# A change to a kernel

A Trainium2 kernel in raw Bass. Each change is traced through the code before it is run; then its result is given, and at the end why.

## The inputs

From the reference program:

~~~python
D_MODEL = 1024
BATCH = 1
SEQ = 256
DEPTH = 1
CHUNK = 64
Q_BLOCK = 128
A_HEADS = 8
A_HEAD_DIM = D_MODEL // 16
A_WIDTH = A_HEADS * A_HEAD_DIM
POOL_WINDOWS = (2, 4, 8, 16)
POOL_GROUPS = len(POOL_WINDOWS)
POOL_WIDTH = D_MODEL // 4
POOL_GROUP_DIM = POOL_WIDTH // POOL_GROUPS
CONV_WIDTH = D_MODEL // 4
CONV_K = 3
N_BRANCH = 3
MIX_WIDTH = A_WIDTH + POOL_WIDTH + CONV_WIDTH
D_FF = 4 * D_MODEL
RMS_EPS = 1e-6
NEG_INF = -1e30
IN_COLS = 3 * A_WIDTH + A_HEADS + POOL_WIDTH + 3 * CONV_WIDTH + N_BRANCH * D_MODEL
MIX_WIDTH_2 = D_MODEL
HEAD_DIM = 64
A_WIDTH_2 = D_MODEL // 4
B_WIDTH = D_MODEL // 2
C_WIDTH = D_MODEL // 4
A_HEADS_2 = A_WIDTH_2 // HEAD_DIM
B_HEADS = B_WIDTH // HEAD_DIM
C_GROUPS = C_WIDTH // HEAD_DIM
IN_COLS_2 = 2 * A_WIDTH_2 + 3 * B_WIDTH + 2 * C_WIDTH
CHUNK_2 = 128
MOBA_BLOCK = 256
MOBA_TOPK = 3
Q_BLK = 64
CONV_WIDTH_2 = 31
MEM_LEN = 256
X_HEADS = 4
X_HEAD_DIM = D_MODEL // X_HEADS
D_FF_2 = 4 * D_MODEL
EPS = 1e-6
def setup_inputs(seed=0):
    out = dict(first_inputs(seed))
    for name, value in second_inputs(seed + 1).items():
        if name != "x":
            out[name + "_2"] = value
    return out
def setup_inputs(seed=0):
    import zlib
    import numpy as np
    out = dict(_drawn_inputs(seed))
    spreads = {}
    factors = {'g_mix_post': 2.904,
     'g_ff_pre': 2.889,
     'g_ff_post': 3.222,
     'b_f': 64.0,
     'pool_scale': 2.904,
     'gate_ln_g_2': 14.076,
     'gate_ln_b_2': 35.165,
     'b_s_2': 25.903,
     'b_dw_2': 3.026,
     'conv_gn_b_2': 20.365,
     'conv_gn_g_2': 4.137,
     'post_ffn_g_2': 2.732}
    for name, (base, spread) in spreads.items():
        noise = np.random.default_rng([zlib.crc32(name.encode()), seed]).standard_normal(out[name].shape)
        drawn = base * np.exp(spread * noise) if base else spread * noise
        out[name] = __import__('jax').numpy.asarray(drawn.astype(out[name].dtype))
    for name, factor in factors.items():
        out[name] = (out[name] * factor).astype(out[name].dtype)
    return out
~~~

## The kernel

This version passes the check below. Parts that the changes do not touch are left out, as marked.

~~~python
from contextlib import ExitStack
import numpy as np
import concourse.bass as bass
import concourse.mybir as mybir
from concourse.alu_op_type import AluOpType as ALU
F32 = mybir.dt.float32
F32R = mybir.dt.float32r
ACT = mybir.ActivationFunctionType
AX = mybir.AxisListType
P = 128
D = 1024
S = 256
NT = S // P
KD = D // P
UK = 2
# ... lines 16 to 35 left out
W_DW, W_CONV, C_POOL, C_BDW, C_GNG, C_GNB, C_LNG, C_LNB = (COL_AT[n] for n in (
# ... lines 37 to 104 left out
def as_f32(ap):
    return ap.bitcast(F32)
# ... lines 107 to 112 left out
        self.sem, self.base = sem, base
    def at(self, n):
        return self.sem, self.base + n
# ... lines 116 to 122 left out
class Turn:
    NAMES = ("norm_squares", "norm_rstd", "normed", "turned", "turned_hi", "turned_lo", "norm_made")
    def __init__(self, shared, scaled_first, halves=(1, 1), made=0):
# ... lines 126 to 129 left out
        self.turned = shared.stage("turned", KD // 2)
        self.hi = shared.stage("turned_hi", KD)
        self.lo = shared.stage("turned_lo", KD)
        self.made = shared.stage("norm_made", made)
# ... lines 134 to 148 left out
class FeedForward:
    NAMES = ("hidden_out", "hidden_taken", "hidden_squared", "hidden_hi", "hidden_made")
    def __init__(self, shared, u0):
# ... lines 152 to 155 left out
        self.hi = shared.stage("hidden_hi", 2 * FF_STEPS)
        self.made = shared.stage("hidden_made", FF_STEPS)
class Attention:
    NAMES = ("scores", "logits_read", "logit_max", "exp", "exp_recip", "prob", "prob_turned", "probT",
             "attended", "attended_hi", "attended_br")
    def __init__(self, shared):
        (self.scores, self.logits, self.max, self.exp, self.recip, self.prob, self.turned, self.probT, self.out,
         self.br_hi, self.br) = (shared.stage(name, 4) for name in self.NAMES)
class Signals:
    def __init__(self, new):
# ... lines 166 to 178 left out
        self.ident_ok, self.upper_ok, self.mask_ok, self.dist_ok, self.consts_ok, self.wsT_ok, self.pad_zero = (
            new("ident_ok"), new("upper_f32_ok"), new("mask_ok"), new("dist_ok"), new("consts_ok"), new("wsT_ok"),
# ... lines 181 to 186 left out
        self.ff1t, self.in2t = Turn(turns, True, halves=(1, 2), made=KD), Turn(turns, True)
# ... lines 188 to 219 left out
        self.gate_shift, self.ws_sums, self.gate_rows = new("gate_shift"), new("w_s_row_sums"), new("gate_rows")
# ... lines 221 to 229 left out
class Memory:
    def __init__(self, nc, ctx):
# ... lines 232 to 234 left out
        self.hi = sb("hi_ring", [RING, UK, UN], F32R)
        self.lo = sb("lo_ring", [RING, UK, UN], F32R)
        with nc.sbuf_tensor("ada_ring", [P, 2, UK, UN], F32) as ada_raw, nc.sbuf_tensor("ada_acc", [P, 4, UN], F32) as acc:
# ... lines 238 to 241 left out
        with nc.sbuf_tensor("h_f32", [P, KD, S], F32) as h_f32:
            self.h_f32 = h_f32[:, :, :]
        self.mem_k_lo = sb("mem_k_lo", [KD, S], F32R)
        self.h_both = sb("h_hi_lo", [KD, 2, S], F32R)
        self.h_hi, self.h_lo = self.h_both[:, :, 0, :], self.h_both[:, :, 1, :]
        self.br_hi = sb("branch_hi", [KD, S], F32R)
        self.br_lo = sb("branch_lo", [KD, S], F32R)
        with nc.sbuf_tensor("mem_k", [P, KD, S], F32) as mem_k:
# ... lines 250 to 264 left out
        self.ones = sb("ones", [P])
# ... lines 266 to 270 left out
        self.adacol = sb("ada_cols", [32])
# ... lines 272 to 286 left out
        self.ws_T = sb("w_s_T", [4, P])
        self.bs_row = sb("b_s_rows", [2, P])
        self.banks = ctx.enter_context(nc.psum_tensor("bank", [P, 8, UN], F32))
        self.bank = [self.banks[:, b, :] for b in range(8)]
# ... lines 291 to 309 left out
        self.hid = self.h_f32[:, 0:4]
# ... lines 311 to 325 left out
    def chunk_ps(self, k):
        return self.bank[4 + k // 2][:, (k % 2) * S:(k % 2) * S + S]
# ... lines 328 to 337 left out
        self.engine, self.sem, self.n = engine, sem, 0
# ... lines 339 to 382 left out
        load(u)
        for a in range(ADA_FIRST, ADA_UNITS):
            if ada_at(a) == u + 1:
                load_ada(a)
    for tt in range(NT):
        for n in range(2):
            cs = slice(n * UN, n * UN + UN)
            sp.wait_ge(*s.post_ff2.x.at(2 * tt + n + 1))
            sp.dma_start(out[0][tt * P:tt * P + P, cs], m.x[:, tt, cs]).then_inc(s.out_done, DMA)
    sp.wait_ge(s.out_done, 2 * NT * DMA)
def act_program(nc, t, m, s):
    act = nc.scalar
    own = Own(act, s.act_own)
    bank, cols, stat, mix, gates = m.bank, m.cols, m.stat, m.mix, m.gates
    def hi(u):
        if u >= UNITS:
            return
        act.wait_ge(s.raw_in[m.slot(u)], (u // RING + 1) * DMA)
        if u >= RING:
            act.wait_ge(s.used, u - (RING - 1))
        act.copy(m.hi[:, m.slot(u)], m.raw[:, m.slot(u)]).then_inc(s.hi_done, 1)
    def after(u):
        hi(u + RING)
    def square_sum(turn, tt, src, junk=m.junk):
        act.activation(junk, src[:, tt, :], ACT.Square, accum_out=stat[:, tt:tt + 1]).then_inc(turn.squares.sem, 1)
        act.wait_ge(*turn.squares.at(tt + 1))
    def scale_rows(turn, tt, src, dst):
        act.wait_ge(*turn.rstd.at(tt + 1))
        act.activation(dst[:, tt, :], src[:, tt, :], ACT.Copy,
                       scale=stat[:, 4 + tt:5 + tt]).then_inc(turn.normed.sem, 1)
    def gain_hi(turn, gain, dst, pairs=range(KD // 2), ps=m.chunk_ps, single=None):
        for b in pairs:
            act.wait_ge(*turn.turned.at(b + 1))
            for k in (2 * b, 2 * b + 1):
# ... lines 417 to 426 stand in the diff
            for k in (2 * b, 2 * b + 1):
                own.then(act.activation(m.h_f32[:, k, :], src(k), ACT.Identity, bias=shift[:, k:k + 1],
                                        scale=gain[:, k:k + 1]))
                act.copy(m.h_hi[:, k, :], m.h_f32[:, k, :]).then_inc(turn.hi.sem, 1)
    def take_half(u_end, b, dst, sem):
        act.wait_ge(s.used, u_end)
        act.copy(dst, bank[b][:, :]).then_inc(sem, 1)
    def take_hi(u_end, b0, dst, sem):
        act.wait_ge(s.used, u_end)
        for i in range(2):
            act.copy(pair(dst, 2 * i), bank[b0 + i][:, :]).then_inc(sem, 1)
    def take_values(u_end, b0, n):
        act.wait_ge(s.used, u_end)
        for i in range(2):
            act.copy(m.mem_v[:, i, n * UN:n * UN + UN], bank[b0 + i][:, :]).then_inc(s.mem_values, 1)
    def load_row(dst, name, sem, c0=0):
        act.dma_start(dst, t[name][0:1, c0:c0 + D].broadcast_to([P, D])).then_inc(sem, DMA)
    def post_square(post, n, tt, b):
        i = 20 + 2 * tt + n
        act.activation(m.junk[:, tt * UN:tt * UN + UN], bank[b][:, :], ACT.Square,
                       accum_out=stat[:, i:i + 1]).then_inc(post.squares.sem, 1)
        act.wait_ge(*post.squares.at(post.nth(n, tt)))
    def post_squares(post, n, banks, u_end):
        act.wait_ge(s.used, u_end)
        for tt in range(NT):
            post_square(post, n, tt, banks[tt])
    def exponentials(a, g, soft):
        act.wait_ge(*a.max.at(g + 1))
        _, negmx, rsum = m.pair_stats(g)
        for e, tt, c0, c1 in parts():
            i = 2 * e + tt
            ins = act.activation(soft[:, e, c0:c1], soft[:, e, c0:c1], ACT.Exp, bias=negmx[:, i:i + 1], scale=0.125,
                                 accum_out=rsum[:, i:i + 1])
        ins.then_inc(a.exp.sem, 1)
    def normalize(a, g, soft):
        act.wait_ge(*a.recip.at(g + 1))
        _, _, rsum = m.pair_stats(g)
        for e, tt, c0, c1 in parts():
            i = 2 * e + tt
            ins = act.activation(soft[:, e, c0:c1], soft[:, e, c0:c1], ACT.Copy, scale=rsum[:, i:i + 1])
        ins.then_inc(a.prob.sem, 1)
    def take_both(a, g, b, turned):
        act.wait_ge(*a.turned.at(g + 1))
        act.copy(turned, m.banks[:, b:b + 2, 0:384]).then_inc(a.probT.sem, 1)
    def attended_hi(a, g, b, tile, n=1):
        act.wait_ge(*a.out.at(g + 1))
        act.copy(m.br_hi[:, tile:tile + n].rearrange("p a s -> p (a s)"), bank[b][:, 0:n * S]).then_inc(a.br_hi.sem, 1)
# ... lines 474 to 479 left out
    for tt in range(NT):
        scale_rows(s.xm, tt, m.x, m.norm)
    for b in (1, 2, 3):
        act.wait_ge(*s.xm.turned.at(b + 1))
        act.copy(pair(m.h_f32, 2 * b), bank[4 + b][:, :]).then_inc(s.x_turned, 1)
    hi(0)
    def affine_quarter(q):
# ... lines 487 to 489 left out
        affine_hi(s.xm, m.adacol[:, 8:16], m.adacol[:, 0:8], (q,), (lambda k: m.h_f32[:, k, :]) if q else m.chunk_ps)
    affine_quarter(0)
    for q in range(RING - 1):
        u = RING * q
        if q == 0:
            hi(u + 1)
        hi(u + 2)
        act.wait_ge(s.used, u + 1)
        act.copy(m.v_more[q - 1] if q else m.v_tok[:, 0, :], bank[4][:, :]).then_inc(s.v_part, 1)
        hi(u + 3)
        hi(u + 4)
        hi(u + 5)
# ... lines 502 to 510 left out
    act.activation(m.tmp16[:, 0, :], m.tmp16[:, 1, :], ACT.Ln, bias=1.0).then_inc(s.fl_ln, 1)
# ... lines 512 to 516 left out
        for g, at in enumerate(ATT1_AT):
# ... lines 518 to 530 left out
    for c in range(6):
        for j in range(RING):
# ... lines 533 to 542 left out
            if 4 <= i < 4 + TAPS3:
                k = i - 4
                act.wait_ge(s.conv_in, 1)
                for tile in range(2):
                    at = W_CONV + 2 * k + tile
                    ins = act.activation(m.conv_taps[k][:, tile, :], m.pad_u[:, tile, k:k + S], ACT.Copy,
                                         scale=cols[:, at:at + 1])
                ins.then_inc(s.conv_tap, 1)
            if i == 13:
                act.wait_ge(s.mixers_ps, 1)
                act.wait_ge(s.conv_ok, 1)
                act.activation(m.br_hi[:, 4, :], bank[7][:, 0:S], ACT.Copy, scale=cols[:, C_POOL:C_POOL + 1])
                act.activation(m.br_hi[:, 5, :], bank[7][:, S:2 * S], ACT.Copy,
                               scale=cols[:, C_POOL + 1:C_POOL + 2]).then_inc(s.mixers_hi, 1)
                act.copy(m.br_hi[:, 6:8, :], m.conv_y1).then_inc(s.mixers_hi, 1)
# ... lines 558 to 562 left out
    def merged_hi(n):
        for i in range(2):
            act.wait_ge(s.merged_turned, 2 * n + i + 1)
            act.copy(two(m.h_hi, 4 * n + 2 * i), m.merged_ps(n, i)).then_inc(s.merged_hi, 1)
    for j in range(2 * RING):
        after(BRANCH + j)
        if j < NT:
            if j == 0:
                act.wait_ge(s.mem_in, DMA)
                act.wait_ge(*s.att1.scores.at(4))
            square_sum(s.mem, j, m.mem, m.kT[:, :, :].rearrange("p a s -> p (a s)"))
        elif j < 2 * NT:
            scale_rows(s.mem, j - NT, m.mem, m.mem)
        if j == RING + 1:
            merged_hi(0)
    for j in range(RING):
        if j == 1:
            merged_hi(1)
        if j == RING - 1:
            post_squares(s.post1, 0, OUT_BANKS[0], OUT + RING)
        after(OUT + j)
        if j in (1, 2):
            gain_hi(s.mem, cols[:, G_MEM:G_MEM + KD], m.memT_hi, range(2 * j - 2, 2 * j))
    act.wait_ge(*s.post1.ahead.at(1))
    post_square(s.post1, 1, 0, OUT_BANKS[1][0])
    after(OUT + RING)
    after(OUT + RING + 1)
    act.wait_ge(s.ff_cols, 2)
    act.wait_ge(*s.post1.x.at(1))
    square_sum(s.ff1t, 0, m.x)
    act.wait_ge(s.used, OUT + 2 * RING)
    post_square(s.post1, 1, 1, OUT_BANKS[1][1])
    after(OUT + RING + 2)
    after(OUT + RING + 3)
# ... lines 597 to 603 stand in the diff
    def feed_forward(f, post, beside=None):
        def hidden_hi(j, w2_end, tile0):
            if w2_end is not None:
                act.wait_ge(s.used, w2_end)
            for i in range(2):
                act.wait_ge(*f.squared.at(2 * j + i + 1))
                act.copy(pair(m.br_hi, tile0 + 2 * i), pair(m.hid, 2 * i)).then_inc(f.hi.sem, 1)
        def hidden_out(j, u_end, banks):
            act.wait_ge(s.used, u_end)
            if j:
                act.wait_ge(*f.made.at(j))
            for i in range(2):
                if j:
                    ins = act.copy(m.hid[:, 2 * i:2 * i + 2, :], m.banks[:, banks[i]:banks[i] + 2, S:2 * S])
                else:
                    ins = act.copy(pair(m.hid, 2 * i), bank[banks[0] + i][:, :])
                ins.then_inc(f.out.sem, 1)
        u = f.u0
        for q in range(RING):
            after(u + q)
        hidden_out(0, u + RING, FF_LEAD)
        hidden_hi(0, None, 0)
        u += RING
        for i in range(FF_STEPS - 1):
            last = i == FF_STEPS - 2
            for q in range(RING):
                after(u + q)
            hidden_out(i + 1, u + RING, FF_BANKS if i else FF_NEXT)
            if last:
                hidden_hi(i + 1, None, 4)
            for q in range(RING):
                after(u + RING + q)
                if beside:
                    beside(i, q)
# ... lines 638 to 660 left out
    gain_hi(s.in2t, cols[:, G_MIX2:G_MIX2 + KD], m.h_hi)
# ... lines 662 to 670 left out
    for u0, dst, sem, b0 in ((Q2, m.qT, s.q2_out, 2), (K2, m.kT, s.k2_out, 0)):
# ... lines 672 to 678 left out
    def follow(step):
# ... lines 680 to 690 left out
        if step == 10:
            act.wait_ge(s.gate_shift, 1)
            for tt in range(NT):
                v = m.vg[:, tt, :]
                act.activation(v, v, ACT.Identity, bias=m.gate_stat[:, 4 + tt:5 + tt],
                               scale=m.gate_stat[:, 6 + tt:7 + tt]).then_inc(s.v_normed, 1)
# ... lines 697 to 705 left out
        if step == 17:
            act.wait_ge(s.conv_scaled, 1)
            for tile in range(2):
                ins = act.activation(m.conv_y2[:, tile, :], m.conv_y2[:, tile, :], ACT.Silu,
                                     bias=cols[:, C_GNB + tile:C_GNB + tile + 1],
                                     scale=cols[:, C_GNG + tile:C_GNG + tile + 1])
# ... lines 712 to 715 left out
    for j in range(RING):
        if j == 0:
            act.wait_ge(s.used, MEM_K1 + 2)
            act.copy(pair(m.mem_k_hi, 6), bank[2][:, :]).then_inc(s.mem_keys_hi, 1)
# ... lines 720 to 750 left out
    gain_hi(s.xqt, cols[:, G_X2:G_X2 + KD], m.h_hi)
# ... lines 752 to 756 left out
    def cross_exponentials(h):
        act.wait_ge(*s.cross.max.at(h + 1))
        _, negmx, rsum = m.head_stats(h)
        for tt in range(NT):
            ins = act.activation(m.cross_prob[h][:, tt, :], bank[4 + h % 2][:, tt * S:tt * S + S], ACT.Exp,
                                 bias=negmx[:, tt:tt + 1], scale=m.r_logit[:, tt:tt + 1], accum_out=rsum[:, tt:tt + 1])
        ins.then_inc(s.cross.exp.sem, 1)
    def cross_turned(h):
        act.wait_ge(*s.cross.turned.at(h + 1))
        act.copy(m.probT[:, h % 2, :], bank[6][:, :]).then_inc(s.cross.probT.sem, 1)
# ... lines 767 to 806 left out
    gain_hi(s.ff2t, cols[:, G_FF2:G_FF2 + KD], m.h_hi, single=0)
# ... lines 808 to 810 left out
def dve_program(nc, m, s):
    dve = nc.vector
    own = Own(dve, s.dve_own)
    bank, cols, stat, mix, gates = m.bank, m.cols, m.stat, m.mix, m.gates
    ada_ops = [0]
    def lo(u):
# ... lines 817 to 819 left out
        dve.tensor_tensor(m.lo[:, m.slot(u)], m.raw[:, m.slot(u)], as_f32(m.hi[:, m.slot(u)]),
                          ALU.subtract).then_inc(s.lo_done, 1)
# ... lines 822 to 835 left out
            if a in (ADA_FIRST, ADA_FIRST + KD):
                dve.wait_ge(s.mix_cols_ps, RING)
            if a == ADA_FIRST + 2 * KD:
                dve.wait_ge(s.gate_row_ps, 1)
            ins = dve.tensor_scalar(acc, w, m.silu_c[:, 0:1], None, ALU.mult)
        else:
            if k == 0:
                dve.wait_ge(s.ada_used, a)
            else:
                own.wait()
            ins = dve.scalar_tensor_tensor(out=acc, in0=w, scalar=m.silu_c[:, kc:kc + 1], in1=acc, op0=ALU.mult,
                                           op1=ALU.add)
        if k == 0 and n == 1:
            own.mark(ins)
        else:
            ins.then_inc(s.ada_used, 1)
    def ada_beside(u):
        if any(ada_at(a) == u for a in range(ADA_FIRST, ADA_UNITS)):
            ada()
    def after(u):
        lo(u + RING)
        ada_beside(u + RING)
    def scale_rows(turn, tt, src):
        dve.wait_ge(*turn.rstd.at(tt + 1))
        w = D // turn.halves[tt]
        for c in range(0, D, w):
            dve.tensor_scalar(m.norm[:, tt, c:c + w], src[:, tt, c:c + w], stat[:, 4 + tt:5 + tt], None,
                              ALU.mult).then_inc(turn.normed.sem, 1)
    def gain_lo(turn, gain, dst_hi, dst_lo, pairs=range(KD // 2), ps=m.chunk_ps, single=None):
        for b in pairs:
            for k in (2 * b, 2 * b + 1):
                dve.wait_ge(*turn.hi.at(k + 1 if b == single else 2 * b + 2))
                dve.scalar_tensor_tensor(out=dst_lo[:, k, :], in0=ps(k), scalar=gain[:, k:k + 1],
                                         in1=as_f32(dst_hi[:, k, :]), op0=ALU.mult,
# ... lines 870 to 880 stand in the diff
        for b in pairs:
            for k in (2 * b, 2 * b + 1):
                shifted_lo(turn, k)
    def take_half(u_end, b, dst, sem):
        dve.wait_ge(s.used, u_end)
        dve.tensor_copy(dst, bank[b][:, :]).then_inc(sem, 1)
    def take_lo(hi_done, b0, hi, dst, sem, n=0):
        for i in range(2):
            dve.wait_ge(hi_done, n + i + 1)
            dve.tensor_tensor(pair(dst, 2 * i), bank[b0 + i][:, :], as_f32(pair(hi, 2 * i)), ALU.subtract).then_inc(sem, 1)
    def keys_lo(n, k):
        dve.wait_ge(s.mem_keys_hi, n + 1)
        dve.tensor_tensor(pair(m.mem_k_lo, k), bank[2][:, :], as_f32(pair(m.mem_k_hi, k)), ALU.subtract).then_inc(s.mem_keys, 1)
    def ada_columns(ps_ok, done, b, n, at, b_at, gain=None):
        dve.wait_ge(ps_ok, 8)
        dve.tensor_tensor(m.adacol[:, at:at + n], bank[b][:, 0:n], cols[:, B_ADA + b_at:B_ADA + b_at + n],
                          ALU.add).then_inc(done, 1)
        if gain is not None:
            dve.wait_ge(done, 1)
            last = m.adacol[:, at + n - KD:at + n]
            dve.scalar_tensor_tensor(out=last, in0=last, scalar=1.0, in1=cols[:, gain:gain + KD], op0=ALU.add,
                                     op1=ALU.mult).then_inc(done, 1)
    def ada_row(ps_ok, rows_in, done, dst, b0):
        dve.wait_ge(ps_ok, 1)
        dve.wait_ge(rows_in, 2 * DMA)
        for i in range(2):
            cs = slice(i * UN, i * UN + UN)
            dve.tensor_tensor(dst[:, cs], dst[:, cs], bank[b0 + i][:, :], ALU.add).then_inc(done, 1)
            dve.wait_ge(done, 2 * i + 1)
            dve.tensor_tensor(dst[:, cs], dst[:, cs], m.rowtmp[:, cs], ALU.mult).then_inc(done, 1)
    def post_scale(post, n, tt, b, row, factor=None):
        dve.wait_ge(*post.squares.at(post.nth(n, tt)))
        cs = slice(n * UN, n * UN + UN)
        if factor is None:
# ... lines 915 to 951 left out
    def attended_lo(a, g, b, tile, n=1):
        dve.wait_ge(*a.br_hi.at(g + 1))
        flat = slice(tile, tile + n)
        dve.tensor_tensor(m.br_lo[:, flat].rearrange("p a s -> p (a s)"), bank[b][:, 0:n * S],
                          as_f32(m.br_hi[:, flat].rearrange("p a s -> p (a s)")), ALU.subtract).then_inc(a.br.sem, 1)
    def split_to_branch(src, tile, n, done):
        ks = slice(tile, tile + n)
        own.then(dve.tensor_copy(m.br_hi[:, ks, :], src))
        dve.tensor_tensor(m.br_lo[:, ks, :], src, as_f32(m.br_hi[:, ks, :]), ALU.subtract).then_inc(done, 1)
    dve.wait_ge(s.cols_in, DMA)
    dve.wait_ge(s.silu_ok, 1)
    def norm_columns(q, b):
# ... lines 964 to 966 left out
        dve.tensor_tensor(quarter(m.adacol, 0), bank[b][:, 0:4].rearrange("p (a b) -> p a b", b=2),
                          quarter(cols, B_ADA), ALU.add).then_inc(s.mix_cols, 1)
        dve.wait_ge(s.mix_cols, 2 * q + 1)
        scale = m.adacol[:, 8 + 2 * q:10 + 2 * q]
        dve.scalar_tensor_tensor(out=scale, in0=scale, scalar=1.0, in1=cols[:, G_MIX + 2 * q:G_MIX + 2 * q + 2],
# ... lines 972 to 983 left out
    dve.tensor_tensor(m.lo[:, 0, 0, :], m.raw[:, 0, 0, :], as_f32(m.hi[:, 0, 0, :]), ALU.subtract).then_inc(s.lo_first, 1)
    norm_columns(0, 0)
    dve.tensor_tensor(m.lo[:, 0, 1, :], m.raw[:, 0, 1, :], as_f32(m.hi[:, 0, 1, :]), ALU.subtract).then_inc(s.lo_done, 1)
    ada()
    shifted_lo(s.xm, 0)
    ada()
    shifted_lo(s.xm, 1)
    for q in range(RING - 1):
        u = RING * q
        if q == 0:
            lo(u + 1)
        for _ in range(2 * UK if q else UK):
            ada()
        lo(u + 2)
        for _ in range(UK):
            ada()
        lo(u + 3)
        for _ in range(UK):
            ada()
        lo(u + 4)
        norm_columns(q + 1, 4)
        lo(u + 5)
# ... lines 1006 to 1034 left out
    own.then(dve.tensor_tensor(lf, m.tmp16[:, 2, :], m.tmp16[:, 0, :], ALU.subtract))
# ... lines 1036 to 1038 left out
    def attention1(step):
        if step == 1:
# ... lines 1041 to 1046 left out
            dve.scalar_tensor_tensor(out=m.key_sums[rows, :], in0=as_f32(m.key_round[rows, :]),
# ... lines 1048 to 1051 left out
        for g, at in enumerate(ATT1_AT):
# ... lines 1053 to 1057 left out
        for g, at in enumerate(ATT1_AT):
# ... lines 1059 to 1065 left out
    for c in range(6):
        for j in range(RING):
# ... lines 1068 to 1075 left out
            if i == 13:
                dve.wait_ge(s.mixers_hi, 1)
                for tile in range(2):
                    ins = dve.scalar_tensor_tensor(out=m.br_lo[:, 4 + tile, :], in0=bank[7][:, tile * S:tile * S + S],
                                                   scalar=cols[:, C_POOL + tile:C_POOL + tile + 1],
                                                   in1=as_f32(m.br_hi[:, 4 + tile, :]), op0=ALU.mult, op1=ALU.subtract)
                ins.then_inc(s.mixers_br, 1)
                dve.wait_ge(s.mixers_hi, 2)
                dve.tensor_tensor(m.br_lo[:, 6:8, :], m.conv_y1, as_f32(m.br_hi[:, 6:8, :]),
                                  ALU.subtract).then_inc(s.mixers_br, 1)
    def merged_lo(n):
        for i in range(2):
            k = 4 * n + 2 * i
            dve.wait_ge(s.merged_hi, 2 * n + i + 1)
            dve.tensor_tensor(two(m.h_lo, k), m.merged_ps(n, i), as_f32(two(m.h_hi, k)),
                              ALU.subtract).then_inc(s.merged_lo, 1)
    for n in range(2):
        for br, (units, banks) in enumerate(zip(((0, 1), (2,), (3,)), BRANCH_BANKS[n])):
            for j in units:
                u = BRANCH + RING * n + j
                if j == units[-1]:
                    dve.wait_ge(s.used, u + 1)
                    dve.wait_ge(s.gates_out, 12)
                    for i, b in enumerate(banks):
                        g = pair(gates, KD * br + 4 * n + 2 * i)
                        dve.tensor_tensor(g if br else pair(m.h_f32, 4 * n + 2 * i), g, bank[b][:, :],
                                          ALU.mult).then_inc(s.gated, 1)
                    for i in range(2 if br else 0):
                        dve.wait_ge(s.gated, 6 * n + 2 * br + i + 1)
                        if br == 2:
                            dve.wait_ge(s.merged_two, 2 * n + i + 1)
                        acc = pair(m.h_f32, 4 * n + 2 * i)
                        dve.tensor_tensor(acc, acc, pair(gates, KD * br + 4 * n + 2 * i),
                                          ALU.add).then_inc(s.merged_sum if br == 2 else s.merged_two, 1)
                after(u)
                if n and j == 1:
                    merged_lo(0)
    for j in range(RING):
        if j in (2, 3):
            gain_lo(s.mem, cols[:, G_MEM:G_MEM + KD], m.memT_hi, m.memT_lo, range(2 * j - 4, 2 * j - 2))
        if j == RING - 1:
            for tt in range(NT):
                post_scale(s.post1, 0, tt, OUT_BANKS[0][tt], m.rows[:, 0, :])
        if j == 1:
            merged_lo(1)
        if j == 1:
            ada_columns(s.ff_cols_ps, s.ff_cols, 3, 8, 24, 32, G_FF)
        after(OUT + j)
    post_scale(s.post1, 1, 0, OUT_BANKS[1][0], m.rows[:, 0, :])
    post_add(s.post1, 0, D)
    after(OUT + RING)
    after(OUT + RING + 1)
    scale_rows(s.ff1t, 0, m.x)
# ... lines 1129 to 1144 stand in the diff
    dve.wait_ge(s.small_in, SMALL_LOADS * DMA)
    for tile in range(2):
        row = m.bs_row[:, tile, :]
        ins = dve.scalar_tensor_tensor(out=row, in0=bank[3][:, tile * P:tile * P + P],
                                       scalar=cols[:, C_LNB + tile:C_LNB + tile + 1], in1=row, op0=ALU.mult, op1=ALU.add)
    ins.then_inc(s.gate_rows, 1)
    def gate_row(step, q):
        if (step, q) == (5, 1):
            ada_row(s.ff_row_ps, s.ff_rows_in, s.ff_row, m.rows[:, 1, :], 0)
    def feed_forward(f, post, row, width, beside=None):
        def take_hidden(j, banks):
            if j:
                for i in range(2):
                    dve.wait_ge(*f.out.at(2 * j + i + 1))
                    h = m.hid[:, 2 * i:2 * i + 2, :]
                    dve.tensor_tensor(h, h, m.banks[:, banks[i]:banks[i] + 2, 0:S],
                                      ALU.add).then_inc(f.taken.sem, 1)
            for i in range(2):
                dve.wait_ge(*(f.taken.at(2 * j + i - 1) if j else f.out.at(i + 1)))
                h = pair(m.hid, 2 * i)
                dve.scalar_tensor_tensor(out=h, in0=h, scalar=0.0, in1=h, op0=ALU.max,
                                         op1=ALU.mult).then_inc(f.squared.sem, 1)
        def hidden_lo(j, tile0):
            for i in range(2):
                dve.wait_ge(*f.hi.at(2 * j + i + 1))
                ins = dve.tensor_tensor(pair(m.br_lo, tile0 + 2 * i), pair(m.hid, 2 * i),
                                        as_f32(pair(m.br_hi, tile0 + 2 * i)), ALU.subtract)
            ins.then_inc(f.made.sem, 1)
        u = f.u0
        for q in range(RING):
            after(u + q)
        take_hidden(0, FF_LEAD)
        hidden_lo(0, 0)
        u += RING
# ... lines 1179 to 1209 left out
    for tt in range(NT):
        scale_rows(s.in2t, tt, m.x)
    after(MEM_K0 + 1)
    after(MEM_K0 + 2)
    gain_lo(s.in2t, cols[:, G_MIX2:G_MIX2 + KD], m.h_hi, m.h_lo)
# ... lines 1215 to 1257 left out
    def gate_mix():
        dve.wait_ge(s.gate_mix_ps, 1)
        dve.wait_ge(s.gate_rows, 1)
# ... lines 1261 to 1273 left out
    def follow(step):
# ... lines 1275 to 1293 left out
        if step == 13:
            dve.wait_ge(s.conv_mean_ps, 1)
            dve.tensor_tensor(conv2, conv2, bank[5][:, :], ALU.subtract).then_inc(s.conv_cen, 1)
# ... lines 1297 to 1335 left out
    gain_lo(s.xqt, cols[:, G_X2:G_X2 + KD], m.h_hi, m.h_lo)
# ... lines 1337 to 1392 left out
    gain_lo(s.ff2t, cols[:, G_FF2:G_FF2 + KD], m.h_hi, m.h_lo, range(0, 2), single=0)
    after(FF2 - 2)
    gain_lo(s.ff2t, cols[:, G_FF2:G_FF2 + KD], m.h_hi, m.h_lo, range(2, 4))
# ... lines 1396 to 1398 left out
def pool_program(nc, t, m, s):
# ... lines 1400 to 1441 left out
    then_sem(pool.memset(m.ones[:, :], 1.0), s.ones_ok, 1)
# ... lines 1443 to 1455 left out
    own.then(pool.memset(as_f32(m.pick[:, :]), 0.0))
    own.then(pool.memset(as_f32(m.key_sums[:, :]), 0.0))
# ... lines 1458 to 1475 left out
    load_small(m.ws_T[:, :, :], t["w_s_T"])
# ... lines 1477 to 1482 left out
    then_sem(pool.affine_select(out=m.ws_T[:, :, :], in_=m.ws_T[:, :, :], compare_op=ALU.is_ge, fill=0.0, base=0,
                                pattern=[[0, 4], [1, P]], channel_multiplier=-1), s.wsT_ok, 1)
# ... lines 1485 to 1487 left out
    for tile in range(2):
# ... lines 1489 to 1493 left out
        for step in range(2 * tile + 2):
            shift = 2 ** step
            rows = slice(64, P) if step == 2 * tile + 1 else slice(0, P)
            dst = bufs[step % 2]
            own.then(pool.tensor_tensor(dst[rows, shift:padw + S], src[rows, shift:padw + S],
                                        src[rows, 0:padw + S - shift], ALU.add))
# ... lines 1500 to 1502 left out
        for rows, buf in ((slice(0, 64), low), (slice(64, P), src)):
            own.then(pool.tensor_tensor(m.pooled[rows, tile, :], buf[rows, padw:padw + S], m.rcount[rows, tile, :],
                                        ALU.mult))
            ins = pool.tensor_tensor(m.pooled[rows, tile, :], m.pooled[rows, tile, :], mix[rows, tile, :], ALU.subtract)
# ... lines 1507 to 1522 left out
    for tt in range(NT):
        post_rstd(s.post1, tt)
        norm_tile(s.ff1t, tt)
# ... lines 1526 to 1532 left out
    then_sem(rstd(stat[:, 8:16], stat[:, 8:16], stat[:, 16:24], 1), s.conv_rstd, 1)
    post_rstds(s.post2)
    norm_both(s.xqt)
    then_sem(pool.tensor_scalar(m.r_logit, m.r_token, 1.0 / 16, 1.0, ALU.mult, ALU.mult), s.r_logit, 1)
    for tt in range(NT):
        post_half(s.post_x, tt)
        post_rstd(s.post_x, tt)
    norm_both(s.ff2t)
    then_sem(pool.tensor_tensor(m.r2, m.r_token, m.r_token, ALU.mult), s.r2_ok, 1)
    own.then(pool.tensor_tensor(m.r4, m.r2, m.r2, ALU.mult))
    own.then(pool.tensor_scalar(m.r4, m.r4, 1.0 / D, 1.0, ALU.mult, ALU.mult))
    for tt in range(NT):
        post_half(s.post_ff2, tt, m.r4[:, tt:tt + 1])
        post_rstd(s.post_ff2, tt, m.r4[:, tt:tt + 1])
def pe_program(nc, m, s):
    pe = nc.tensor
    bank, mix = m.bank, m.mix
    free = {}
    def claim(*banks):
        for b in banks:
            if b in free:
                pe.wait_ge(*free.pop(b))
    def three_passes(out, a_hi, a_lo, b_hi, b_lo, start, stop):
        pe.matmul(out, a_hi, b_hi, start=start, stop=False, skip_group_check=True)
        pe.matmul(out, a_hi, b_lo, start=False, stop=False, skip_group_check=True)
        return pe.matmul(out, a_lo, b_hi, start=False, stop=stop, skip_group_check=True)
    def lead_features(u, k0, x_hi, x_lo, banks, first, last, turn):
        pe.wait_ge(s.lo_done, u + 1)
        slot = m.slot(u)
        for k in range(UK):
            pe.wait_ge(*turn.hi.at(k0 + k + 1))
            for f in range(4):
                fc = slice(f * P, f * P + P)
                out = bank[banks[f // 2]][:, (f % 2) * S:(f % 2) * S + S]
# ... lines 1567 to 1572 stand in the diff
                mm = pe.matmul(bank[banks[f // 2]][:, (f % 2) * S:(f % 2) * S + S], m.hi[:, slot, k, fc],
                               x_lo[:, k0 + k, :], start=False, stop=last and k == UK - 1, skip_group_check=True)
        return mm
    def lead_tokens(u, k0, x_hi, x_lo, outs, first, last, turn, claims=()):
        pe.wait_ge(s.lo_done if u else s.lo_first, u + 1)
        slot = m.slot(u)
        for k in range(UK):
            if k and not u:
                pe.wait_ge(s.lo_done, 1)
            pe.wait_ge(*turn.hi.at(k0 + k + 1))
            for tt in reversed(range(NT)):
                if k == 0 and claims:
                    claim(claims[tt])
                tok = slice(tt * P, tt * P + P)
                pe.matmul(outs[tt], x_hi[:, k0 + k, tok], m.hi[:, slot, k, :], start=first[tt] and k == 0, stop=False,
                          skip_group_check=True)
                pe.matmul(outs[tt], x_hi[:, k0 + k, tok], m.lo[:, slot, k, :], start=False, stop=False,
                          skip_group_check=True)
            pe.wait_ge(*turn.lo.at(k0 + k + 1))
            for tt in reversed(range(NT)):
                tok = slice(tt * P, tt * P + P)
                mm = pe.matmul(outs[tt], x_lo[:, k0 + k, tok], m.hi[:, slot, k, :], start=False,
                               stop=last[tt] and k == UK - 1, skip_group_check=True)
        return mm
    def unit_features(u, k0, x_hi, x_lo, banks, first, last, tiles=4, beside=None):
        pe.wait_ge(s.lo_done, u + 1)
        slot = m.slot(u)
        for k in range(UK):
            for f in range(tiles):
                fc = slice(f * P, f * P + P)
                mm = three_passes(bank[banks[f // 2]][:, (f % 2) * S:(f % 2) * S + S], m.hi[:, slot, k, fc],
                                  m.lo[:, slot, k, fc], x_hi[:, k0 + k, :], x_lo[:, k0 + k, :],
                                  first and k == 0 and f % 2 == 0, last and k == UK - 1)
                if beside:
                    beside(tiles * k + f)
        return mm
    def unit_both(u, k0, x_both, tops, first, last):
# ... lines 1610 to 1612 left out
        for k, f, fc, b in tiles:
            pe.matmul(b, m.hi[:, slot, k, fc], x_both[:, k0 + k].rearrange("p a s -> p (a s)"), start=first and k == 0,
                      stop=False, skip_group_check=True)
        for k, f, fc, b in tiles:
            mm = pe.matmul(b[:, 0:S], m.lo[:, slot, k, fc], x_both[:, k0 + k, 0, :], start=False,
                           stop=last and k == UK - 1, skip_group_check=True)
        return mm
    def unit_tokens(u, k0, x_hi, x_lo, outs, first, last, cols=slice(0, UN), start_first=True, beside=None,
# ... lines 1621 to 1623 left out
        for k in range(UK):
            for tt in tiles:
                tok = slice(tt * P, tt * P + P)
                mm = three_passes(outs[tt], x_hi[:, k0 + k, tok], x_lo[:, k0 + k, tok], m.hi[:, slot, k, cols],
                                  m.lo[:, slot, k, cols], first[tt] and k == 0 and (start_first or tt == 0),
# ... lines 1629 to 1632 left out
    def tall_features(u, j, x_hi, x_lo, b):
        pe.wait_ge(s.lo_done, u + 1)
        hi, lo = m.tall(m.hi, u), m.tall(m.lo, u)
        for k in range(2 * UK):
            for f in range(2):
                fc = slice(f * P, f * P + P)
                mm = three_passes(bank[b][:, f * S:f * S + S], hi[:, k, fc], lo[:, k, fc], x_hi[:, 2 * UK * j + k, :],
# ... lines 1640 to 1651 left out
    def transposes(turn, src, tt, chunks, ps=m.chunk_ps):
        for k in chunks:
            ins = pe.transpose(ps(k)[:, tt * P:tt * P + P], src[:, tt, k * P:k * P + P], m.ident[:, :])
            if tt == NT - 1 and k % 2:
                ins.then_inc(turn.turned.sem, 1)
    def keep_busy(n):
        if n:
            claim(0)
        for _ in range(n):
            pe.matmul(bank[0][:, :], m.h_hi[:, 0, 0:P], m.h_both[:, 0].rearrange("p a s -> p (a s)"), start=True, stop=True)
    def turn_normed(turn, ahead=None):
# ... lines 1663 to 1670 left out
    def turn_x(turn, post, idle=0):
# ... lines 1672 to 1678 left out
    def ada_column(slot, b, i, done):
        pe.matmul(bank[b][:, i:i + 1], m.ada_acc[:, slot + i // 4, i % 4 * P:i % 4 * P + P], m.ones[:, 0:1], start=True,
                  stop=True, skip_group_check=True).then_inc(done, 1)
    def ada_columns(slot, slabs, b):
        for i in range(slabs):
            for j in range(4):
                mm = pe.matmul(bank[b][:, 4 * i + j:4 * i + j + 1], m.ada_acc[:, slot + i, j * P:j * P + P],
                               m.ones[:, 0:1], start=True, stop=True, skip_group_check=True)
        return mm
    def ada_row(slot, b0):
        claim(b0, b0 + 1)
        for i in range(2):
            row = m.ada_late[:, i * UN:i * UN + UN] if slot is None else m.ada_acc[:, slot + i, :]
            mm = pe.matmul(bank[b0 + i][:, :], m.ones[:, :], row, start=True, stop=True)
        return mm
    def memory_slab(u, n, b0, after=None, beside=None):
# ... lines 1695 to 1705 left out
    def run_up(n):
        for _ in range(n):
            pe.matmul(bank[1][:, 0:S], m.ones[:, :], m.x[:, 0, 0:S], start=True, stop=True)
# ... lines 1709 to 1714 left out
    for b in range(4):
        free[4 + b] = s.xm.hi.at(2)
# ... lines 1717 to 1722 left out
        free[b] = s.mix_cols, 2 * q + 1
# ... lines 1724 to 1728 left out
    def forget_logits(i):
# ... lines 1730 to 1733 left out
        for k in (2 * (i % 4), 2 * (i % 4) + 1):
            mm = pe.matmul(bank[4][:, tt * NH:tt * NH + NH], m.h_f32[:, k, tt * P:tt * P + P], m.w_fl[:, k, :],
# ... lines 1736 to 1739 left out
    def cumulative():
# ... lines 1741 to 1746 left out
        pe.matmul(b[:, NH:2 * NH], m.ones[:, :], m.nlogf8[:, 0, 0, :], start=True, stop=False)
# ... lines 1748 to 1752 left out
        free[6], free[7] = (s.cum_out, 1), (s.key_sums, 1)
    norm_columns(0, 0)
    run_up(3)
    for q in range(RING):
        for j, i in enumerate(FIRST_SLABS):
# ... lines 1758 to 1760 left out
            if i == 2:
                lead_tokens(u, UK * q, m.h_hi, m.h_lo, (bank[4][:, :], bank[5][:, :]), (True, q == 0),
                            (True, q == RING - 1), s.xm, (4, 5)).then_inc(s.used, 1)
                free[4] = (s.v_part, q + 1) if q < RING - 1 else (s.v_sum, q)
            else:
# ... lines 1766 to 1768 left out
                features(u, q, m.h_hi, m.h_lo, 2 * i, beside=beside)
            if u == 13:
                free[0] = free[1] = s.q_out, 2
    free[5] = s.v_sum, 4
    free[2] = free[3] = s.k_out, 2
    free[6] = free[7] = s.mixA_out, 2
# ... lines 1775 to 1783 left out
        free[banks[0]] = free[banks[1]] = a.logits.at(g + 1)
# ... lines 1785 to 1787 left out
        mm = pe.matmul(bank[banks[e]][:, c0:c1], m.pick[:, head:head + 1].to_broadcast([P, P]),
                       m.key_sums[:, 0:c1 - c0], start=False, stop=True, skip_group_check=True)
        if i == 3:
            scored(a, g, banks, mm)
    def turn_prob(a, g, banks, soft):
# ... lines 1793 to 1797 left out
        ins.then_inc(a.turned.sem, 1)
        free[banks[0]] = free[banks[1]] = a.probT.at(g + 1)
    def attend(a, g, b, turned):
        claim(b)
        pe.wait_ge(*a.probT.at(g + 1))
        for e in range(2):
            vc = slice((2 * g + e) * DH, (2 * g + e) * DH + DH)
            o = bank[b][64 * e:64 * e + 64]
            pT = turned[:, e, :]
# ... lines 1807 to 1810 left out
        free[b] = a.br.at(g + 1)
    def beside1(step):
        here = ATT1_AT.index(step) if step in ATT1_AT else None
        turn = ATT1_AT.index(step - 5) if step - 5 in ATT1_AT else None
        turned = ATT1_AT.index(step - 6) if step - 6 in ATT1_AT else None
        if here is None and turn is None and turned is None:
            return None
        def beside(i):
            if i == 0 and turned is not None:
                if turned == 0:
                    pe.wait_ge(s.v_sum, 4)
                attend(s.att1, turned, 6, m.turned1[turned])
# ... lines 1823 to 1857 left out
    for j in range(RING):
        features(MIX_B + j, j, m.h_hi, m.h_lo, 0, beside=beside1(j))
        attention1(j)
    free[0] = free[1] = s.mixB_out, 2
    for c in range(6):
        b0 = 2 * ((c + 1) % 2)
        claim(b0, b0 + 1)
        for j in range(RING):
            i = RING * c + j
            tokens(GATES + i, UK * j, m.h_hi, m.h_lo, b0, j == 0, j == RING - 1,
# ... lines 1868 to 1883 left out
    def turn_merged(n, tt):
# ... lines 1885 to 1887 left out
        for c in range(4):
            ins = pe.transpose(m.merged_ps(n, c // 2)[:, c % 2, tt * P:tt * P + P],
                               pair(m.h_f32, 4 * n + 2 * tt)[:, c * P:c * P + P], m.ident[:, :])
# ... lines 1891 to 1913 left out
    for j in range(RING):
        pe.wait_ge(s.merged_lo, j + 1)
        tokens(OUT + j, UK * j, m.h_hi, m.h_lo, OUT_BANKS[0][0], j == 0, j == RING - 1,
# ... lines 1917 to 1919 left out
        if j in (1, 2):
# ... lines 1921 to 1924 left out
            free[2 * j + 2], free[2 * j + 3] = s.mem.lo.at(4 * j - 2), s.mem.lo.at(4 * j)
    claim(*OUT_BANKS[1])
    for tt in range(NT):
        for j in range(RING):
            mm = tile_of(tt, OUT + RING + j, UK * j, m.h_hi, m.h_lo, OUT_BANKS[1][0], j == 0, j == RING - 1)
# ... lines 1930 to 1934 left out
        free[OUT_BANKS[n][tt]] = s.post1.scaled.at(s.post1.nth(n, tt))
# ... lines 1936 to 1941 left out
    def feed_forward(f, t, post, beside=None):
        def second_slab(step, tile0):
            pe.wait_ge(*f.made.at(step + 1))
# ... lines 1945 to 1951 left out
        u = f.u0
        claim(0, 1)
        for q in range(RING):
            leading(u + q, q, m.h_hi, m.h_lo, FF_LEAD[0], t)
        u += RING
        claim(2, 3, 4, 5, 6, 7)
        for i in range(FF_STEPS - 1):
            if i:
                claim(0, 1, 2, 3)
                pe.wait_ge(*f.taken.at(2 * i))
            for q in range(RING):
                unit_both(u + q, UK * q, m.h_both, FF_BANKS if i else FF_NEXT, q == 0, q == RING - 1).then_inc(s.used, 1)
            u += RING
            second_slab(i, 0)
            u += RING
        if post.order is BY_HALF:
            second_slab(FF_STEPS - 1, 4)
        else:
            pe.wait_ge(*f.made.at(FF_STEPS))
            for tt in range(NT):
                for q in range(RING):
                    mm = tile_of(tt, u + q, 4 + UK * (q % 2), m.br_hi, m.br_lo, 4 + 2 * (q // 2), False, q % 2 == 1)
                    if tt == 1:
                        mm.then_inc(s.used, 1)
                    elif q % 2:
                        mm.then_inc(post.ahead.sem, 1)
        for n, tt in BY_HALF:
            free[4 + 2 * n + tt] = post.scaled.at(post.nth(n, tt))
        for b in range(4):
            free[b] = f.taken.at(2 * FF_STEPS - 2)
    def early_keys(tt):
        if tt == 0:
            claim(2)
            pe.wait_ge(*s.mem.lo.at(KD))
# ... lines 1986 to 1999 stand in the diff
    def turn_in2(i):
        if i in (1, 2):
            tt = i - 1
            if tt == 0:
                claim(4, 5, 6, 7)
            pe.wait_ge(*s.in2t.normed.at(tt + 1))
            transposes(s.in2t, m.norm, tt, range(KD))
            for b in range(4):
                free[4 + b] = s.in2t.lo.at(2 * b + 2)
    memory_slab(MEM_K0, 0, 2, beside=turn_in2)
    claim(0, 1)
    for j in range(RING):
        leading(GLU2 + j, j, m.h_hi, m.h_lo, 0, s.in2t)
    free[0], free[1] = (s.glu, 1), (s.glu_sig, 1)
    claim(2, 3)
    for j in range(RING):
        features(Q2 + j, j, m.h_hi, m.h_lo, 2)
    free[2] = free[3] = s.q2_out, 2
    claim(0, 1)
    for j in range(RING):
        features(K2 + j, j, m.h_hi, m.h_lo, 0)
    free[0] = free[1] = s.k2_out, 2
    def pair_banks(g):
        return (4, 5) if g % 2 == 0 else (6, 7)
    def scores2(g):
        claim(*pair_banks(g))
        if g == 0:
            pe.wait_ge(s.q2_out, 2)
            pe.wait_ge(s.k2_out, 2)
        scores(s.att2, g, pair_banks(g))
    def turn2(g):
        turn_prob(s.att2, g, pair_banks(g), m.soft2[g])
    def attend2(g):
        attend(s.att2, g, (7, 6, 4, 6)[g], m.turned2[g])
    def gate_mix():
        claim(2)
        pe.wait_ge(s.v_normed, 2)
        pe.wait_ge(s.wsT_ok, 1)
        for h in range(4):
            for tt in range(NT):
                c0 = (h // 2) * S + tt * P
                mm = pe.matmul(bank[2][64 * (h % 2):64 * (h % 2) + 64, c0:c0 + P], m.vg[:, tt, h * 64:h * 64 + 64],
                               m.ws_T[:, h, :], start=True, stop=True)
        mm.then_inc(s.gate_mix_ps, 1)
        free[2] = s.gate_mixed, 1
# ... lines 2045 to 2058 left out
        free[5] = s.conv_var, 1
# ... lines 2060 to 2069 left out
        free[5] = s.conv_scaled, 1
# ... lines 2071 to 2096 left out
    for j in range(RING):
        first, last = j == 0, j == RING - 1
        unit_features(GELU2 + j, UK * j, m.h_hi, m.h_lo, (0,), first, last, tiles=2)
        unit_tokens(GELU2 + j, UK * j, m.h_hi, m.h_lo, (bank[1][:, 0:S], bank[1][:, S:2 * S]), (first,) * NT, (last,) * NT,
# ... lines 2101 to 2105 left out
    for j in range(RING):
        tokens(V2 + j, UK * j, m.h_hi, m.h_lo, 2, j == 0, j == RING - 1)
# ... lines 2108 to 2123 left out
    def turn_xq(j):
        if j == 1:
            turn_x(s.xqt, s.post2)
            for b in range(4):
                free[4 + b] = s.xqt.lo.at(2 * b + 2)
# ... lines 2129 to 2141 left out
        free[b] = s.cross.exp.at(h + 1)
    def cross_turn(h):
# ... lines 2144 to 2149 left out
        ins.then_inc(s.cross.turned.sem, 1)
        free[6] = s.cross.probT.at(h + 1)
# ... lines 2152 to 2160 left out
        free[7] = s.cross.br.at(h + 1)
# ... lines 2162 to 2176 left out
    for c in range(2):
        b0 = 2 - 2 * c
        claim(b0, b0 + 1)
        for j in range(RING):
            if c == 0:
                leading(XQ + j, j, m.h_hi, m.h_lo, b0, s.xqt)
            else:
                features(XQ + RING + j, j, m.h_hi, m.h_lo, b0)
# ... lines 2185 to 2206 left out
    for b in range(4):
        free[4 + b] = s.ff2t.lo.at(2 * b + 2)
# ... lines 2209 to 2242 left out
~~~

## The check

Each version is built for the chip and then run in the instruction-level simulator with its race detector on. The run must end, and the outputs must be finite and agree with the reference within bounds. A version can fail by a data race, a semaphore race, a deadlock, NaN or inf, wrong values, a read of memory that it has not written, or a refusal by the build. The simulator fills memory that was never written with NaN and refuses most reads of bytes that still belong to an earlier tile.

## Change 1, to the kernel above

~~~diff
--- before.py
+++ after.py
@@ -417,10 +417,12 @@
                 if b == single and k % 2:
                     act.wait_ge(*turn.lo.at(k))
                 act.activation(dst[:, k, :], ps(k), ACT.Copy, scale=gain[:, k:k + 1]).then_inc(turn.hi.sem, 1)
-    def shifted_hi(turn):
+    def shifted_hi(turn, gain, shift):
         for k in range(KD):
-            act.wait_ge(*turn.made.at(k + 1))
-            act.copy(m.h_hi[:, k, :], m.h_f32[:, k, :]).then_inc(turn.hi.sem, 1)
+            if k % 2 == 0:
+                act.wait_ge(*turn.turned.at(k // 2 + 1))
+            act.activation(m.h_hi[:, k, :], m.chunk_ps(k), ACT.Identity, bias=shift[:, k:k + 1],
+                           scale=gain[:, k:k + 1]).then_inc(turn.hi.sem, 1)
     def affine_hi(turn, gain, shift, pairs=range(KD // 2), src=m.chunk_ps):
         for b in pairs:
             act.wait_ge(*turn.turned.at(b + 1))
@@ -597,7 +599,7 @@
     act.wait_ge(*s.post1.x.at(2))
     square_sum(s.ff1t, 1, m.x)
     after(MEM_KE)
-    shifted_hi(s.ff1t)
+    shifted_hi(s.ff1t, m.adacol[:, 24:32], m.adacol[:, 16:24])
     after(MEM_KE + 1)
     act.copy(pair(m.mem_k_hi, 4), bank[2][:, :]).then_inc(s.mem_keys_hi, 1)
     load_row(m.rows[:, 0, :], "post_mix_g_2", s.post_mix_row_in)
@@ -870,11 +872,15 @@
                                          op1=ALU.subtract).then_inc(turn.lo.sem, 1)
     def shifted(turn, gain, shift, k):
         if k % 2 == 0:
-            dve.wait_ge(*turn.turned.at(k // 2 + 1))
+            dve.wait_ge(*turn.hi.at(k + 2))
         dve.tensor_scalar(m.h_f32[:, k, :], m.chunk_ps(k), gain[:, k:k + 1], shift[:, k:k + 1], ALU.mult,
                           ALU.add).then_inc(turn.made.sem, 1)
     def shifted_lo(turn, k):
         dve.wait_ge(*turn.hi.at(k + 1))
+        dve.tensor_tensor(m.h_lo[:, k, :], m.h_f32[:, k, :], as_f32(m.h_hi[:, k, :]),
+                          ALU.subtract).then_inc(turn.lo.sem, 1)
+    def made_lo(turn, k):
+        dve.wait_ge(*turn.made.at(k + 1))
         dve.tensor_tensor(m.h_lo[:, k, :], m.h_f32[:, k, :], as_f32(m.h_hi[:, k, :]),
                           ALU.subtract).then_inc(turn.lo.sem, 1)
     def affine_lo(turn, pairs):
@@ -1129,16 +1135,16 @@
     post_scale(s.post1, 1, 1, OUT_BANKS[1][1], m.rows[:, 0, :])
     post_add(s.post1, 1, D)
     after(OUT + RING + 2)
+    scale_rows(s.ff1t, 1, m.x)
     after(OUT + RING + 3)
-    scale_rows(s.ff1t, 1, m.x)
     dve.wait_ge(s.ff_cols, 2)
     for k in range(KD):
         shifted(s.ff1t, m.adacol[:, 24:32], m.adacol[:, 16:24], k)
         if k:
-            shifted_lo(s.ff1t, k - 1)
+            made_lo(s.ff1t, k - 1)
         if k == KD // 2:
             after(MEM_KE)
-    shifted_lo(s.ff1t, KD - 1)
+    made_lo(s.ff1t, KD - 1)
     after(MEM_KE + 1)
     keys_lo(0, 4)
     dve.wait_ge(s.ws_sums, 1)
@@ -1567,6 +1573,7 @@
                 pe.matmul(out, m.hi[:, slot, k, fc], x_hi[:, k0 + k, :], start=first and k == 0 and f % 2 == 0, stop=False,
                           skip_group_check=True)
                 pe.matmul(out, m.lo[:, slot, k, fc], x_hi[:, k0 + k, :], start=False, stop=False, skip_group_check=True)
+        for k in range(UK):
             pe.wait_ge(*turn.lo.at(k0 + k + 1))
             for f in range(4):
                 fc = slice(f * P, f * P + P)
@@ -1986,14 +1993,16 @@
         tall_features(MEM_KE + tt, tt, m.memT_hi, m.memT_lo, 2)
         if tt:
             free[2] = s.mem_keys, 1
-            claim(3)
-            pe.wait_ge(s.wsT_ok, 1)
-            for h in range(4):
-                mm = pe.matmul(bank[3][64 * (h % 2):64 * (h % 2) + 64, h // 2 * P:h // 2 * P + P], m.ones[:, 0:64],
-                               m.ws_T[:, h, :], start=True, stop=True)
-            mm.then_inc(s.ws_sums, 1)
-            free[3] = s.gate_rows, 1
+    def spatial_sums():
+        claim(3)
+        pe.wait_ge(s.wsT_ok, 1)
+        for h in range(4):
+            mm = pe.matmul(bank[3][64 * (h % 2):64 * (h % 2) + 64, h // 2 * P:h // 2 * P + P], m.ones[:, 0:64],
+                           m.ws_T[:, h, :], start=True, stop=True)
+        mm.then_inc(s.ws_sums, 1)
+        free[3] = s.gate_rows, 1
     turn_normed(s.ff1t, early_keys)
+    spatial_sums()
     for b in range(4):
         free[4 + b] = s.ff1t.lo.at(2 * b + 2)
     feed_forward(s.ff1, s.ff1t, s.post_ff1, gate_row)
~~~

### Trace

1. The diff, hunk by hunk.
- ACT `shifted_hi`: waits `turned` instead of `made`, and writes `h_hi[k]` straight from `chunk_ps(k)` (banks 4 to 7) by an Identity activation with per-partition scale and bias.
- Its call passes `adacol[:, 24:32]` and `adacol[:, 16:24]`.
- DVE `shifted`: waits `hi.at(k + 2)` on even k in place of `turned`. New `made_lo` waits `made.at(k + 1)`.
- DVE: `scale_rows(s.ff1t, 1, m.x)` moves ahead of `after(OUT + RING + 3)`, and `made_lo` replaces `shifted_lo` for ff1t.
- PE `lead_features`: the lo passes move to a second k loop.
- PE: the `ws_T` sums (bank 3, `ws_sums`) move out of `early_keys` to after `turn_normed`.

2. Does ACT read PSUM that the PE has finished? `transposes` increments `turned` at odd k of tt = 1, so count b + 1 means that both halves of chunks 2b and 2b+1 are in bank 4 + b. ACT waits 1 at k=0, 2 at k=2, 3 at k=4, 4 at k=6. At k=1 it relies on the k=0 wait, and chunk 1 is in the same bank. The Trainium skill says MATMULs complete in program order, so the tt = 0 halves are in too. The PE is then on a later bank or done. This closes.

3. Can ACT and DVE meet in one bank? The PSUM page makes any two engines in one bank and quadrant a collision, reads included. DVE at k=0 waits `hi.at(2)`, so both ACT reads of bank 4 are complete and ACT is on bank 5 or later. At k=2 it waits `hi.at(4)`, and at k=6 `hi.at(8)`, the last ACT increment. DVE only follows, so no overlap exists. PE reuse of the banks is held by `free[4 + b] = s.ff1t.lo.at(2 * b + 2)`. That increment is `made_lo(2b+1)`, behind both `shifted` reads, themselves behind ACT's reads. This closes.

4. Are the ACT operands legal and written? The engine takes `[P,1]` scale and bias operands and reads PSUM. `gain_hi` already writes `h_hi` in F32R from `chunk_ps`, so the rounded output form is in use. Is `adacol` ready for ACT? `ada_columns(s.ff_cols_ps, s.ff_cols, 3, 8, 24, 32, G_FF)` writes 24:32, with count 2 on the finished gain. ACT carries `act.wait_ge(s.ff_cols, 2)` before `square_sum(s.ff1t, 0, m.x)`, ahead of `shifted_hi`. The writer of 16:24 is in left-out lines. DVE's own read of it follows the same `ff_cols` count, and the printed DVE lines from the `ff_cols` write to `shifted` contain no write of 16:24. A DVE write likely stands earlier in that queue, which the skill calls strict FIFO, and count 2 covers it for ACT.

5. Trace `made_lo`. DVE at k=0: wait hi 2, write `h_f32[0]`, made 1. At k=1: write `h_f32[1]`, made 2, then `made_lo(0)` waits made 1 and subtracts `h_hi[0]`, complete since hi ≥ 2. At k=4: wait hi 6, write, `made_lo(3)` waits made 4, then `after(MEM_KE)`. After k=7, `made_lo(7)` waits made 8, with hi 8 already seen at k=6. The VectorE page warns that a same-engine read after write needs a semaphore; the `made` wait supplies it. Only DVE now increments and waits on it, and its base reserves KD counts for this turn (`made=KD`). No count is ambiguous.

6. Do the values agree? ACT forms gain·x + shift by one fused rounding and then rounds to F32R; DVE forms it by multiply and add. The two may differ in the last fp32 bit. `h_lo` is `h_f32 - h_hi`, so hi + lo reproduces the DVE value whatever ACT rounded to. The difference costs nothing visible.

7. What ordering did ACT lose with its `made` waits? Three later ACT writes need checking.
- `load_row(m.rows[:, 0, :], ...)` overwrites what DVE's `post_scale(s.post1, 1, 1, ...)` reads. ACT's `act.wait_ge(*s.post1.x.at(2))` follows `post_add` of tt 1, so it stays ordered.
- `hidden_out(0)` writes `m.hid`, that is `h_f32[:, 0:4]`, which `made_lo` reads. It waits `used` for u + RING, and the fourth `leading` call waits `turn.lo` to 8, behind every `made_lo`.
- `pair(m.mem_k_hi, 4)` is written after turned 4 with no wait on DVE. The printed lines show no overlap of it with `h_f32` or `h_lo`, though its declaration is left out.
`mem_k_lo` is allocated straight after the `h_f32` block closes, so it may share its bytes. `keys_lo(0, 4)` writes it on DVE behind `made_lo(7)`, whose wait for made 8 shows `made_lo(4)` and `made_lo(5)` complete, and ACT no longer reads `h_f32` here. This closes.

8. Are old readers of `h_hi` done before ACT writes it? The OUT matmuls and anything else on the PE before the transposes precede turned 1. The old copy came after `made`, which came after turned 1, so the relation to PE reads is the same. `h_lo` is written after hi, hence after turned.

9. Can the moved `scale_rows` deadlock? It waits rstd 2: pool, behind ACT `square_sum(s.ff1t, 1, ...)`, behind ACT `after(OUT + RING + 3)`, behind `raw_in` of unit OUT+2·RING+3. That raw slot was last used by unit OUT+RING+3, whose lo is DVE's `after(OUT + 3)`, already done. An ada load ahead of that raw load needs a slot of the six-slot ada ring, freed by an ada six earlier. DVE does at most one per unit here, so that one is not the delayed unit's. ACT's `used` need is OUT+RING+4, from lo values already made, and `post1.x` count 2 is `post_add` before the move. No edge returns to the delayed `after`. `early_keys` needs lo of MEM_KE and MEM_KE+1; if MEM_KE is OUT+2·RING, as the sequence of `after` calls suggests, `after(OUT + RING)` and `after(OUT + RING + 1)` supply them. The loop closes without a cycle.

10. `lead_features`: k=0 issues hi passes with `start` at f=0 and f=2, clearing each bank once; f=1 and f=3 find clear bits and overwrite. k=1 accumulates, then lo passes for k=0 and 1 accumulate with `stop` on the last. Waiting hi k0+2 before lo k0+1 could hang only if hi k0+2 needed this PE unit. `gain_hi` with `single=0` waits `lo.at(1)` at k=1, and `gain_lo` gives it after `hi.at(1)`; the PE is not in that chain. For ff1t `shifted_hi` gives every hi count without waiting for any lo. The sum is complete.

11. `spatial_sums`: `claim(3)` pops whichever entry the earlier position would have popped unless `turn_normed` uses bank 3; part of its body is left out. The same four matmuls write bank 3. DVE reads it after `ws_sums`, after `keys_lo(0, 4)`. PE reaches the sums after transposes fed by DVE lines well before that wait. `free[3] = s.gate_rows, 1` is met in `feed_forward` by `claim(2, 3, ...)`, and DVE gives `gate_rows` without needing any later PE work. No cycle arises.

12. No fault was found. The riskiest new access is ACT reading banks 4 to 7 beside DVE; `dve.wait_ge(*turn.hi.at(k + 2))` closes it. The residual risk lies in unseen aliases of `mem_k_hi` and the unseen writer of `adacol` 16:24. The forecast is that the version passes.

Verdict before the run: it passes the check (chance of passing: 88 in 100).

### Result

The version passed the check.

## Why change 1 passed

A near version deadlocked:

~~~text
DeadlockException: Deadlock detected!
simulate(): machine quiescent with 15 timeline(s) still parked — deadlock:
  Core 0: DVE waits for an instruction of its own.
  Core 0: DVE is stuck at I-2022 (TensorTensor, kernel.py:880): norm_made (Sem148) is 0 and must be >= 1. DVE I-2519 (TensorScalarPtr, kernel.py:876) would add 1, but comes 294 instructions after this wait, on the same engine; 7 more instructions would add to it.
  Core 0: ACT is stuck at I-692 (TensorCopy, kernel.py:500): used (Sem106) is 0 and must be >= 1. PE I-3888 (Matmult, kernel.py:1597) would add 1, but comes 8
~~~

From that version to this one:

~~~diff
--- before.py
+++ after.py
@@ -877,4 +877,8 @@
                           ALU.add).then_inc(turn.made.sem, 1)
     def shifted_lo(turn, k):
+        dve.wait_ge(*turn.hi.at(k + 1))
+        dve.tensor_tensor(m.h_lo[:, k, :], m.h_f32[:, k, :], as_f32(m.h_hi[:, k, :]),
+                          ALU.subtract).then_inc(turn.lo.sem, 1)
+    def made_lo(turn, k):
         dve.wait_ge(*turn.made.at(k + 1))
         dve.tensor_tensor(m.h_lo[:, k, :], m.h_f32[:, k, :], as_f32(m.h_hi[:, k, :]),
@@ -1138,8 +1142,8 @@
         shifted(s.ff1t, m.adacol[:, 24:32], m.adacol[:, 16:24], k)
         if k:
-            shifted_lo(s.ff1t, k - 1)
+            made_lo(s.ff1t, k - 1)
         if k == KD // 2:
             after(MEM_KE)
-    shifted_lo(s.ff1t, KD - 1)
+    made_lo(s.ff1t, KD - 1)
     after(MEM_KE + 1)
     keys_lo(0, 4)
~~~

The riskiest point is the shared helper `shifted_lo`. For `s.xm`, ACT writes both buffers: `own.then(act.activation(m.h_f32[:, k, :], ...))`, then `act.copy(m.h_hi[:, k, :], m.h_f32[:, k, :])`, which increments `turn.hi`. So `dve.wait_ge(*turn.hi.at(k + 1))` covers both operands there. For `s.ff1t`, DVE's `shifted` writes `h_f32` after ACT's `hi` count, so the subtraction needs `made`. `made_lo` is used on that path only.

The near version put the `made` wait inside `shifted_lo` itself, so `shifted_lo(s.xm, 0)` waited for it too. The message shows `norm_made` at 0 needing 1, and its next increment (I-2519, likely the first `shifted` of ff1t) 294 instructions later on DVE itself. With the 7 more it names, that makes the 8 (KD) increments of ff1t. The message does not name the call, but the `>= 1` fits k = 0 of xm. ACT's park on `used` is likely a consequence: without `xm` lo the PE never finishes a unit.

The deciding rule comes from the code and the message: an engine cannot wait for an increment that stands later in its own queue.

In the passing version the PSUM reads also stay apart: `dve.wait_ge(*turn.hi.at(k + 2))` keeps DVE out of a bank until ACT has read both chunks.

The trace in hindsight. The forecast was right. Steps 3 and 5 decided it: the bank order by `hi.at(k + 2)` and the same-engine read covered by `made`. Step 5 traced `made_lo` for ff1t but never asked why `shifted_lo` stayed for xm, the very risk the near run exposes. Step 4 rested on left-out lines for the writer of `adacol` 16:24, step 7 on the place of `mem_k_hi`, whose declaration is left out, step 9 on a conditional value of MEM_KE, and step 11 on the unseen part of `turn_normed`. The pass shows that none of these fails in the simulator; it says nothing beyond that about the chip.

To carry over. When a helper shared by several callers gets a new wait, list every caller and find, for each, which engine increments that semaphore before the call; a count that only one path produces is to be waited for on that path only.
